# A change to a kernel

A Trainium2 kernel in raw Bass. Each change is traced through the code before it is run; then its result is given, and at the end why.

## The inputs

From the reference program:

~~~python
D_MODEL = 1024
BATCH = 1
SEQ = 1024
DEPTH = 1
N_MEM = 256
D_MIX = D_MODEL
RET_WIDTH = D_MIX // 2
RET_HEADS = 4
RET_HEAD_DIM = RET_WIDTH // RET_HEADS
POOL_WIDTH = D_MIX - RET_WIDTH
POOL_WINDOWS = (2, 4, 8, 16)
POOL_GROUP = POOL_WIDTH // len(POOL_WINDOWS)
IN_COLS = 4 * RET_WIDTH + POOL_WIDTH
CHUNK = 128
ROPE_BASE = 10000.0
XA_HEADS = 4
XA_HEAD_DIM = D_MODEL // XA_HEADS
D_FF = ((8 * D_MODEL // 3 + 255) // 256) * 256
CONV_WIDTH = 3
EPS = 1e-6
DEPTH_2 = 2
N_A_LAYERS = DEPTH_2 // 2
N_B_LAYERS = DEPTH_2 - N_A_LAYERS
HEAD_DIM = 128
GDN_HEADS = D_MODEL // HEAD_DIM
GDN_DK = HEAD_DIM
GDN_DV = HEAD_DIM
GDN_WIDTH = GDN_HEADS * HEAD_DIM
CONV_K = 4
CHUNK_2 = 64
FOX_HEADS = D_MODEL // HEAD_DIM
FOX_WIDTH = FOX_HEADS * HEAD_DIM
Q_BLOCK = 128
_drawn_inputs = setup_inputs
def setup_inputs(seed=0):
    out = dict(first_inputs(seed))
    for name, value in second_inputs(seed + 1).items():
        if name != "x":
            out[name + "_2"] = value
    return out
def setup_inputs(seed=0):
    import zlib
    import numpy as np
    out = dict(_drawn_inputs(seed))
    spreads = {}
    factors = {'ret_gn_g': 5.262,
     'xa_norm_g': 8.0,
     'mem_norm_g': 8.0,
     'ffn_norm_g': 3.037,
     'ffn_conv_b': 6.038,
     'kv_k_norm_2': 3.038,
     'fox_q_norm_2': 4.098}
    for name, (base, spread) in spreads.items():
        noise = np.random.default_rng([zlib.crc32(name.encode()), seed]).standard_normal(out[name].shape)
        drawn = base * np.exp(spread * noise) if base else spread * noise
        out[name] = __import__('jax').numpy.asarray(drawn.astype(out[name].dtype))
    for name, factor in factors.items():
        out[name] = (out[name] * factor).astype(out[name].dtype)
    return out
~~~

## The kernel

This version passes the check below. Parts that the changes do not touch are left out, as marked.

~~~python
import math
from contextlib import ExitStack
import numpy as np
import concourse.bass as bass
from concourse import mybir
F32 = mybir.dt.float32
F32R = mybir.dt.float32r
I32 = mybir.dt.int32
ALU = mybir.AluOpType
ACT = mybir.ActivationFunctionType
AX_X = mybir.AxisListType.X
P = 128
S = 1024
# ... lines 14 to 16 left out
NB = S // P
# ... lines 18 to 31 left out
MASKED = 1e30
# ... lines 33 to 61 left out
        runs = []
        for e, slab in enumerate(slabs[t:t + KT]):
            i = at[slab]
            if runs and i % KT and i == runs[-1][1] + runs[-1][2]:
                runs[-1][2] += 1
            else:
                runs.append([e, i, 1])
        tiles.append(runs)
    return tiles
FO_TURN, FO_SLABS, FO_GROUPS = half_plan(FO_A)
FO_TILES = (len(FO_SLABS) + KT - 1) // KT
T_END = T_FO + FO_TILES
EV_RET, EV_MEM = 0, T_WOUT
EV_XQ = EV_MEM + 2 * KT
EV_FF = EV_XQ + KT
EV_GDN = EV_FF + 2 * PAIRS
EV_GO = EV_GDN + 4 * GDN_HEADS
EV_FOX = EV_GO + KT
EV_FO = EV_FOX + 4 * FOX_HEADS
PART = KT - 2
GO_ORDER = [(m, k) for k in range(KT - 1) for m in range(2)] + [(m, k) for m in range(2, KT) for k in range(KT - 1)]
FINAL = [PART, PART + 1] + list(range(PART))
FO_ORDER = [(0, 0), (0, 1), (1, 0), (1, 1)] + GO_ORDER[4:]
FO_PIECES = slab_pieces(FO_SLABS, FO_ORDER)
VEC_NAMES = (("mix_g", KT), ("mem_g", KT), ("xa_g", KT), ("ffn_g", KT), ("final_g", KT), ("gdn_g", KT),
             ("gdn_post_g", KT), ("kv_g", KT), ("fox_g", KT), ("fox_post_g", KT), ("gn_g", RET_HEADS),
             ("pool_scale", 4), ("o_g", 1), ("kn_g", 1), ("qn_g", 1), ("ff_b", 2 * PAIRS),
             ("ff_w", 3 * 2 * PAIRS), ("gdn_w", CONV_K * 3 * GDN_HEADS), ("inv_freq", 1))
VEC_AT, _n = {}, 0
for _name, _width in VEC_NAMES:
# ... lines 92 to 98 stand in the diff
for _name, _width in CONST_NAMES:
    CONST_AT[_name] = _n
    _n += _width
CONST_COLS = _n
N_AB = 2 * GDN_HEADS
N_SMALL = N_AB + FOX_HEADS
LOG_GAMMA = np.log1p(-np.exp2(-5.0 - np.arange(RET_HEADS)))
RET_DECAY = [float(v) for v in np.exp(LOG_GAMMA * P).astype(np.float32)]
TWO_PI_HI, TWO_PI_MID = 6.28125, 1.9340515136718750e-3
TWO_PI_LO = 2 * math.pi - TWO_PI_HI - TWO_PI_MID
ROUND_MAGIC = 1.5 * 2.0 ** 23
# ... lines 110 to 116 stand in the diff
    c["dmat"] = np.concatenate([np.where(col >= row, np.exp(lg * np.maximum(col - row, 0)), 0.0)
                                for lg in LOG_GAMMA], 1)
    c["xi"] = np.concatenate([np.exp(lg * (col + 1.0)) * np.ones((P, 1)) for lg in LOG_GAMMA], 1)
    c["zeta"] = np.exp(LOG_GAMMA[None, :] * (P - 1 - row))
    c["pool_rcnt"] = np.concatenate([1.0 / np.minimum(np.arange(PAD) + 1, w)[None, :] * np.ones((P, 1))
                                     for w in POOL_WINDOWS], 1)
    return np.concatenate([np.asarray(c[n], np.float32) for n, _ in CONST_NAMES], 1)
def build(nc, w_stream, x_t, mem_t, positions, vecs, rows, small_w, pool_w, consts, x_spill, c_rows, out):
    ctx = ExitStack()
    with ctx:
        def sb(name, shape, dt=F32):
            return ctx.enter_context(nc.sbuf_tensor(name, shape, dt))
        def sem(name):
            return ctx.enter_context(nc.semaphore(name))
        raw = [sb(f"w_raw{i}", [P, KT, P]) for i in range(2)]
        whi = [sb(f"w_hi{i}", [P, KT, P], F32R) for i in range(2)]
        wlo = [sb(f"w_lo{i}", [P, KT, P], F32R) for i in range(2)]
        const = sb("const", [P, CONST_COLS])
        vec = sb("vec", [P, VEC_COLS])
        row = sb("row", [P, N_SMALL])
        poolw = sb("poolw", [P, 4, P])
        small_raw = sb("small_raw", [P, KT, N_SMALL])
        small_hl = sb("small_hl", [P, KT, 2 * N_SMALL], F32R)
        tiny = sb("tiny", [P, 16, 64])
        stat = sb("stat", [P, 32])
        by_head = sb("gdn_cols", [P, 2, 7, NB])
        rn = sb("rstd_cols", [P, 8 * NB])
        state = sb("state", [P, P])
        rhs_r = sb("rhs_r", [P, P])
        v_new = sb("v_new", [P, P])
# ... lines 147 to 177 left out
        X = xres[:, :, :].rearrange("p k s -> p (k s)")
# ... lines 179 to 183 left out
        AT, MT, TI, TT, V_RAW = [X[:, G0 + i * S:G0 + (i + 1) * S] for i in range(5)]
# ... lines 185 to 215 left out
        def cn(name, i=0, width=P):
            at = CONST_AT[name] + i * width
            return const[:, at:at + width]
        def vc(name, i):
            return vec[:, VEC_AT[name] + i:VEC_AT[name] + i + 1]
        def chunks(ap):
            return ap.rearrange("p (n c) -> p n c", c=P)
        def ck(ap, n):
            return ap[:, n * P:(n + 1) * P]
        def over(ap, n):
            return ap.rearrange("p (a c) -> p a c", a=1).broadcast_to([P, n, P])
        ident, ones, triu = cn("ident"), cn("ones"), cn("triu")
# ... lines 228 to 231 left out
        spilled, stored = sem("spilled"), sem("stored")
        w_gained, w_hi_done, w_split = sem("w_gained"), sem("w_hi_done"), sem("w_split")
        small_step, small_split = sem("small_step"), sem("small_split")
        eps_set = sem("eps_set")
        pe_slot = sem("pe_slot")
        tile_out, tile_added = sem("tile_out"), sem("tile_added")
        sq_ready, sq_added = sem("sq_ready"), sem("sq_added")
        norm_mm, norm_root, norm_scaled = sem("norm_mm"), sem("norm_root"), sem("norm_scaled")
        norm_rstd, norm_wide, wide_out = sem("norm_rstd"), sem("norm_wide"), sem("wide_out")
        post_scaled, fin_scaled = sem("post_scaled"), sem("fin_scaled")
        gd_tap3 = sem("gd_tap3")
        h_hi_done, h_lo_done = sem("h_hi_done"), sem("h_lo_done")
        h_free = sem("h_free")
        act_step, dve_step = sem("act_step"), sem("dve_step")
        angles, rope_tab = sem("angles"), sem("rope_tab")
        roped = sem("roped")
        ret_turned, ret_kz, ret_v = sem("ret_turned"), sem("ret_kz"), sem("ret_v")
        ret_scores, ret_probs = sem("ret_scores"), sem("ret_probs")
        ret_kv, ret_states, ret_out = sem("ret_kv"), sem("ret_states"), sem("ret_out")
        y_squared, y_scaled, y_root, y_done = sem("y_squared"), sem("y_scaled"), sem("y_root"), sem("y_done")
        z_gate, y_rstd, y_wide = sem("z_gate"), sem("y_rstd"), sem("y_wide")
        pads_zero, pool_in, pool_mm, pool_y = sem("pads_zero"), sem("pool_in"), sem("pool_mm"), sem("pool_y")
        mem_turned, mem_v = sem("mem_turned"), sem("mem_v")
        xa_scores, xa_max, xa_exp, xa_probs = sem("xa_scores"), sem("xa_max"), sem("xa_exp"), sem("xa_probs")
        xa_turned, xa_pt, xa_out, xa_y = sem("xa_turned"), sem("xa_pt"), sem("xa_out"), sem("xa_y")
        ff_taps, ff_conv, ff_gate, ff_prod = sem("ff_taps"), sem("ff_conv"), sem("ff_gate"), sem("ff_prod")
        act_hi_done, act_lo_done = sem("act_hi_done"), sem("act_lo_done")
        down_mm, down_ev = sem("down_mm"), sem("down_ev")
        gates_mm, gates_out, gates_e, gates_ready = sem("gates_mm"), sem("gates_out"), sem("gates_e"), sem("gates_ready")
        cum_mm, gc_out, gc_diff, gc_ready = sem("cum_mm"), sem("gc_out"), sem("gc_diff"), sem("gc_ready")
        gd_conv, gd_silu, gd_ktok, gd_root = sem("gd_conv"), sem("gd_silu"), sem("gd_ktok"), sem("gd_root")
# ... lines 263 to 269 stand in the diff
        gd_kk, gd_mt, gd_attn_mm, gd_attn = sem("gd_kk"), sem("gd_mt"), sem("gd_attn_mm"), sem("gd_attn")
        gd_kdec, v_turned, gd_vb = sem("gd_kdec"), sem("v_turned"), sem("gd_vb")
        gd_cols, y_summed, gd_o = sem("gd_cols"), sem("y_summed"), sem("gd_o")
        inv_turn, inv_tt = sem("inv_turn"), sem("inv_tt")
        inv_x_mm, inv_x, inv_y_mm, inv_t = sem("inv_x_mm"), sem("inv_x"), sem("inv_y_mm"), sem("inv_t")
        ch_ks, ch_r, ch_vn_mm, ch_vn, ch_s_mm, ch_s = (sem("ch_ks"), sem("ch_r"), sem("ch_vn_mm"), sem("ch_vn"),
                                                       sem("ch_s_mm"), sem("ch_s"))
        fx_turned, fx_sq, fx_root, fx_qk = sem("fx_turned"), sem("fx_sq"), sem("fx_root"), sem("fx_qk")
        fx_v = sem("fx_v")
        share_mm, share_added = sem("share_mm"), sem("share_added")
        c_ready, c_out = sem("c_ready"), sem("c_out")
        fx_s_mm, fx_s, fx_exp, fx_p = sem("fx_s_mm"), sem("fx_s"), sem("fx_exp"), sem("fx_p")
        fx_turn, fx_pt, fx_o, fx_y = sem("fx_turn"), sem("fx_pt"), sem("fx_o"), sem("fx_y")
        fx_rstd, fx_wide, fx_recip = sem("fx_rstd"), sem("fx_wide"), sem("fx_recip")
        out_ready = sem("out_ready")
        RET, GDN, FOX = RET_HEADS, GDN_HEADS, FOX_HEADS
        NMIX, NMEM, NXA, NFF, NFIN, NGDN, NGP, NFOX, NFP = range(9)
        FREE_XA, FREE_XO, FREE_FF, FREE_GO, FREE_FO = [i * (KT - 1) for i in range(1, 6)]
        S_MIX, S_FF, S_GDN, S_GP, S_FOX, S_FP = range(6)
        W_MIX, W_FF, W_GDN, W_FIN, W_GP, W_FOX, W_FP = range(7)
        HMIX, HRET, HMEM, HXA, HXO, HFF, HGDN, HGO, HFOX, HFO = range(10)
        Y_GDN, Y_FOX = RET, RET + GDN
        PLANES_ZERO = 32
        F_MM, F_OUT, F_E, F_READY = 2, 2, 2, 1
        C_MM, C_MOVED = 2, 16
        MIX_HELD = [0, W_MIXED] + [i % 3 for i in range(2, len(MIX_OUT))]
        XO_EARLY = 2 * 2 * (KT - 2)
        XO_HIGH = [(XA_HEADS - 1, 21), (XA_HEADS - 1, 23), (XA_HEADS - 1, 25), (XA_HEADS - 1, 27), (XA_HEADS, 0), (XA_HEADS, 1)]
        XO_LOW = XO_HIGH[0:4] + [(XA_HEADS, 2), (XA_HEADS, 3)]
        XO_STEPS = ((0, 2), (1, 2), (11, 9), (14, 11), (17, 12), (27, 19), (30, 20), (31, XO_EARLY))
        N_GROUPS = 2 * KT * (KT - 1)
        OUT_POOL = 5
        X_BACK = 11
        W_FIRST = 2
        POOL_AT = (36, 46, 60)
        SUM_PE = 4
        SUM_GP = 2
        SQ_FIN, SQ_FOX, SQ_FP = KT * NFIN, KT * NFOX, KT * (NFP + 1)
        ACC = {0: H[:, 2, :], 1: H[:, 3, :]}
        FO_STEPS = ((0, 4), (26, 49), (50, 91), (67, len(FO_GROUPS)))
        GO_FROM, GO_TO = 1, 62
        RET_LAG = {1: 10}
        def xa_at(w):
            late = 1 if w == XA_HEADS else 0
            return 1, 10 + late, 13 + late
        def xo_groups(s):
            for (a, first), (b, last) in zip(XO_STEPS, XO_STEPS[1:]):
                if a <= s <= b:
                    return first + (last - first) * (s - a) // (b - a)
            return 0
        def go_groups(w, s):
            return N_GROUPS * min(max(s - GO_FROM, 0), GO_TO - GO_FROM) // (GO_TO - GO_FROM) if w == GDN else 0
        RISE = {1: 3, 2: 2, 3: 1}
        LEVEL_SLOTS = 3
        def level_at(w):
            return 9 + RISE.get(w, 0)
        def values_at(w):
            return level_at(w) + LEVEL_SLOTS * (len(LEVELS) - 1) + 1
        def chain_at(w):
            return level_at(w) + LEVEL_SLOTS * len(LEVELS)
        def front_at(w):
# ... lines 331 to 336 stand in the diff
            for (a, first), (b, last) in zip(FO_STEPS, FO_STEPS[1:]):
                if a <= s <= b:
                    return first + (last - first) * (s - a) // (b - a)
            return 0
        FO_MM, FO_ADDED = PART + KT - 1, PART
        def fo_units(lo, hi):
            return [(m, c, f) for _, m, k, c, f in FO_GROUPS[lo:hi]
                    if (c == 1 and k == KT - 2 if f is None else k == KT - 1)]
        def rows_of(flat, h):
            return flat.rearrange("(h n) t -> h (n t)", n=NB)[h:h + 1].broadcast_to([P, S])
        def store_rows(engine, flat, src):
            return engine.dma_start(flat.rearrange("(h n) t -> n h t", n=NB), src)
        def half(c):
            return slice(c * HALF, (c + 1) * HALF)
        def half_squares(c, f):
            if (c, f) == (1, KT - 1):
                return N[:, 1, half(1)]
            return gp[f % 2][:, half(1 - c)] if c or f < KT - 2 else N[:, f % 2, half(c)]
        def parts_done(order, lo, hi):
            return [m for m in range(PART) if lo <= 2 * order.index((m, KT - 2)) + 1 < hi]
        def squares(j, k):
            if j == NMIX:
                return ps[k % 2][:, :]
            if j == NMEM:
                return pb[:, (k % 2) * HALF:(k % 2) * HALF + N_MEM]
            if j == NGP:
                return {0: N[:, 0, :], 1: N[:, 1, :], 2: pa, 3: pb, 4: pa, 5: pb, 6: N[:, 0, :], 7: N[:, 1, :]}[k]
            return N[:, 2 + k % 2, :] if j == NXA else N[:, k % 2, :]
        def cols_of_head(h, i, n):
            return by_head[:, h % 2, i:i + n, :].rearrange("p a n -> p (a n)")
# ... lines 367 to 373 left out
        def _(sp):
# ... lines 375 to 388 left out
            for n in range(T_FOX - T_GDN):
# ... lines 390 to 394 left out
                if n == 3:
                    sp.wait_ge(zeroed, 1)
                    sp.dma_start(whole(t_plane), chunks(TI)).then_inc(planes_out, 16)
                    sp.dma_start(whole(tt_plane), chunks(TI)).then_inc(planes_out, 16)
                    sp.wait_ge(rows_moved, 16)
                    sp.wait_ge(planes_out, PLANES_ZERO)
                    sp.dma_start(TI, g_row(0)).then_inc(rows_in, 16)
                if n % 4 == 3 and 0 < n // 4 < GDN:
                    h = n // 4
                    sp.wait_ge(inv_x_mm, len(LEVELS) * h)
                    sp.dma_start(TI, g_row(h)).then_inc(rows_in, 16)
                h = (n - 5) // 4 if n > 5 else 0
                if n == 4 or (n % 4 == 1 and 0 < h < GDN):
# ... lines 408 to 411 left out
                    sp.dma_start(whole(mt_plane), chunks(MT)).then_inc(planes_out, 16)
                    sp.wait_ge(planes_out, PLANES_ZERO + 16 * (h + 1))
                    sp.dma_start(B_MT[:, 0:SQ].rearrange("p (r c) -> p r c", c=BLK), diagonal(mt_plane)).then_inc(diag_in, 16)
                if n == 5 or (n % 4 == 2 and 0 < h < GDN):
# ... lines 416 to 420 left out
                    sp.dma_start(chunks(TI), whole(t_plane)).then_inc(ti_in, 16)
# ... lines 422 to 424 left out
                    sp.dma_start(chunks(TT), whole(tt_plane)).then_inc(tt_in, 16)
# ... lines 426 to 450 left out
        def _(pool):
# ... lines 452 to 457 left out
            def split_slot(t, s, turn, into=None, behind=False):
# ... lines 459 to 463 left out
                nc.gpsimd.tensor_tensor(wlo[d][:, :, :], raw[s][:, :, :], whi[d][:, :, :].bitcast(F32),
                                        ALU.subtract).then_inc(w_split, 1)
# ... lines 466 to 470 left out
            nc.gpsimd.tensor_tensor(wlo[0][:, first, :], raw[0][:, first, :], whi[0][:, first, :].bitcast(F32),
                                    ALU.subtract).then_inc(small_step, 1)
# ... lines 473 to 475 left out
            nc.gpsimd.tensor_tensor(wlo[0][:, others, :], raw[0][:, others, :], whi[0][:, others, :].bitcast(F32),
                                    ALU.subtract).then_inc(w_split, 1)
            pool.wait_ge(w_hi_done, 2)
            nc.gpsimd.tensor_tensor(wlo[1][:, :, :], raw[1][:, :, :], whi[1][:, :, :].bitcast(F32),
                                    ALU.subtract).then_inc(w_split, 1)
            pool.dma_start(H[:, 3, :].bitcast(I32), positions.broadcast_to([P, S])).then_inc(pos_loaded, 16)
            for dst, src in ((const[:, :], consts), (row[:, :], rows.broadcast_to([P, N_SMALL])),
# ... lines 483 to 493 left out
            for c, width in ((0, N_AB), (N_AB, FOX)):
                nc.gpsimd.tensor_tensor(small_hl[:, :, 2 * c + width:2 * (c + width)], small_raw[:, :, c:c + width],
                                        small_hl[:, :, 2 * c:2 * c + width].bitcast(F32), ALU.subtract).then_inc(small_split, 1)
# ... lines 497 to 546 left out
            def fox_split(i, j):
# ... lines 548 to 552 left out
                nc.gpsimd.tensor_tensor(wlo[s][:, :, :], raw[s][:, :, :], whi[s][:, :, :].bitcast(F32),
                                        ALU.subtract).then_inc(w_split, 1)
# ... lines 555 to 562 left out
            for k in range(KT):
                pool.wait_ge(h_hi_done, KT * HFOX + k + 1)
                nc.gpsimd.tensor_tensor(hlo[:, k, :], xres[:, k, :], hhi[:, k, :].bitcast(F32), ALU.subtract).then_inc(h_lo_done, 1)
# ... lines 566 to 580 left out
        def _(pe):
# ... lines 582 to 700 left out
            def half_sums(c):
                pe.wait_ge(sq_added, SQ_FP + KT * (c + 1))
                parts = (N[:, 2, :], N[:, 1, :])[0:1 + c]
                for i, part in enumerate(parts):
                    if i:
                        pe.wait_ge(sq_ready, SQ_FP + 2 * KT)
                    for n in range(4 * c, 4 * c + 4):
                        at = c * HALF + n % 4
                        last = mm(pa[:, at:at + 1], ck(part, n), ones[:, 0:1], start=(i == 0 and n == 4 * c),
                                  stop=(i == c and n == 4 * c + 3))
                last.then_inc(norm_mm, 1)
            def half_spread(c):
                pe.wait_ge(norm_rstd, S_FP + 1 + c)
                for n in range(4 * c, 4 * c + 4):
                    last = nc.tensor.transpose(ck(pa, n), R_TMP[:, n:n + 1].broadcast_to([P, P]), ident)
                last.then_inc(norm_wide, 1)
            def token_sums(dst, src):
                for n in range(NB):
                    last = mm(dst[:, n:n + 1], ck(src, n), ones[:, 0:1], start=True, stop=True)
                return last
            def spread(dst, cols):
                for n in range(NB):
                    last = nc.tensor.transpose(ck(dst, n), cols[:, n:n + 1].broadcast_to([P, P]), ident)
                return last
            def norm_sum(j, width=S):
                pe.wait_ge(sq_added, KT * (j + 1))
                src = N[:, 2, :] if j != NMEM else H[:, 1, 0:N_MEM]
                for c in range(2):
                    w = width // 2
                    last = mm(pa[:, c * w:c * w + w], ones, src[:, c * w:c * w + w], start=True, stop=True)
                last.then_inc(norm_mm, 1)
            def sums(dst, src, done):
                for c in range(2):
                    last = mm(dst[:, c * HALF:(c + 1) * HALF], ones, src[:, c * HALF:(c + 1) * HALF],
                              start=True, stop=True)
                last.then_inc(done, 1)
            def turn8(dst, src, done):
                for n in range(NB):
                    last = nc.tensor.transpose(ck(dst, n), ck(src, n), ident)
# ... lines 740 to 777 left out
            def ret_among(w):
                def at(s):
# ... lines 780 to 788 left out
                    if w:
                        ret_head(w - 1, s - RET_LAG.get(w, 0))
# ... lines 791 to 835 left out
            def xa_turn(g, f):
# ... lines 837 to 839 left out
                for b in range(2):
                    for q in range(4):
                        last = nc.tensor.transpose(pb[:, b * HALF + q * P:b * HALF + (q + 1) * P],
                                                   H[:, 2, q * N_MEM + b * P:q * N_MEM + (b + 1) * P], ident)
# ... lines 844 to 852 left out
            def xa_among(w):
                def at(s):
# ... lines 855 to 857 left out
                    if w == 0 and s == 18:
                        pe.wait_ge(norm_root, NXA + 1)
                        pe.wait_ge(tile_out, EV_MEM + 2 * KT)
                        for b in range(2):
                            for k in range(KT):
                                last = nc.tensor.transpose(ck(ps[b][:, :], k),
                                                           H[:, 2:4, :].rearrange("p a (k m) -> p (a k) m", m=N_MEM)[:, k, b * P:(b + 1) * P],
                                                           ident)
# ... lines 866 to 949 left out
            def narrow_turn(w, src, done):
                for n in range(NB):
                    last = nc.tensor.transpose(pb[:, n * w:(n + 1) * w], ck(src[0:w, :], n), ident[0:w, 0:w])
                last.then_inc(done, 1)
            def gdn_start(s):
# ... lines 955 to 962 left out
                if s == 9:
                    pe.wait_ge(sq_added, SQ_FIN + 2 * KT)
                    for n in range(NB):
                        for j in range(2):
                            last = mm(pa[:, 2 * n + j:2 * n + j + 1], ck(ACC[j], n), ones[:, 0:1], start=False, stop=(n == NB - 1 and j == 1))
# ... lines 968 to 977 left out
                if s == 27:
                    pe.wait_ge(gates_ready, 1)
                    mm(pb[:, 0:64], triu, tiny[:, 5, :], start=True, stop=True)
                    mm(pb[:, 64:128], ones, tiny[:, 5, :], start=True, stop=True).then_inc(cum_mm, 1)
                if s == 30:
                    pe.wait_ge(gc_out, 1)
                    nc.tensor.transpose(pb[0:64, 128:256], tiny[:, 7, :], ident).then_inc(cum_mm, 1)
# ... lines 985 to 1001 left out
            def gdn_front(h, s):
                k, q = H[:, h % 2, :], yt[:, h, :]
                at = front_at(h)
                if s == key_turn_at(h):
# ... lines 1006 to 1010 left out
                    for n in range(NB // 2):
                        last = nc.tensor.transpose(ck(pb, n), ck(k, n), ident)
                    last.then_inc(gd_turned, 1)
                if s == key_turn_at(h) + 3:
                    pe.wait_ge(gd_ktok, 2 * h + 1)
                    for n in range(NB // 2):
                        last = nc.tensor.transpose(ck(pb, n), ck(k, NB // 2 + n), ident)
# ... lines 1018 to 1035 left out
            def gdn_back(g, w, s):
                for l, b in enumerate(LEVELS):
                    at = level_at(w) + LEVEL_SLOTS * l
                    if s == at:
# ... lines 1040 to 1044 left out
                        for n in range(NB):
                            if l < NL - 1:
                                last = mm(pa[:, n * 64:n * 64 + 64], ck(MT, n), even(ck(TI, n), b), start=True, stop=True)
                            else:
                                last = mm(pa[64:P, n * 64:n * 64 + 64], ck(MT, n)[0:64, 64:P], ck(TI, n)[0:64, 0:64],
# ... lines 1050 to 1068 left out
                    if s == at + LEVEL_SLOTS and l < NL - 1:
# ... lines 1070 to 1076 left out
                        turn8(pb, TI, inv_turn)
# ... lines 1078 to 1124 left out
            for i, part in enumerate([N[:, 2, :]] + [squares(NGP, k) for k in range(KT - SUM_GP, KT)]):
                if i:
                    pe.wait_ge(sq_ready, KT * NGP + KT - SUM_GP + i)
                for n in range(NB):
                    last = mm(pa[:, n:n + 1], ck(part, n), ones[:, 0:1], start=(i == n == 0), stop=(i == SUM_GP and n == NB - 1))
# ... lines 1130 to 1132 left out
            def fox_start(s):
# ... lines 1134 to 1146 left out
                if s == 48:
                    pe.wait_ge(wide_out, 4)
                    pe.wait_ge(gates_ready, F_READY + 1)
                    mm(pb[:, 0:64], triu, tiny[:, 11, :], start=True, stop=True)
                    mm(pb[:, 64:128], ones, tiny[:, 11, :], start=True, stop=True).then_inc(cum_mm, 1)
                if s == 52:
                    pe.wait_ge(c_ready, 1)
                    nc.tensor.transpose(pb[0:64, 128:256], tiny[:, 13, :], ident).then_inc(cum_mm, 1)
# ... lines 1155 to 1163 left out
            def fox_turn(g, q, r):
# ... lines 1165 to 1168 left out
                for b in range(4 * r, min(q + 1, 4 * r + 4)):
                    last = nc.tensor.transpose(ck(pb, b - 4 * r), X4(3 + q % 2)[:, b * P:(b + 1) * P], ident)
# ... lines 1171 to 1244 left out
        def _(act):
# ... lines 1246 to 1360 left out
            for w in range(RET + 1):
                g, h = w - 1, w
                for s in range(65):
# ... lines 1364 to 1382 left out
                    s -= RET_LAG.get(w, 0)
                    if s == 0:
# ... lines 1385 to 1387 left out
                        A(K_TOK, pa, ACT.Copy, scale=cn("zeta", g, 1)).then_inc(ret_kz, 1)
# ... lines 1389 to 1527 left out
            def gdn_gates():
                act.wait_ge(gates_mm, 2)
                A(tiny[:, 0:4, :].rearrange("p i x -> p (i x)").rearrange("p (a n c) -> p n a c", a=2, n=NB),
                  pb[:, 0:2 * NB * N_AB].rearrange("p (n a c) -> p n a c", n=NB, a=2), ACT.Copy).then_inc(gates_out, 1)
                act.wait_ge(gates_e, 1)
                done(A(tiny[:, 3, :], tiny[:, 3, :], ACT.Exp, scale=-1.0))
                done(A(tiny[:, 6, :], tiny[:, 6, :], ACT.Exp, scale=-1.0))
                done(A(row[:, 0:GDN], row[:, 0:GDN], ACT.Exp))
                settle()
                A(tiny[:, 3, :], tiny[:, 3, :], ACT.Ln, bias=1.0).then_inc(gates_e, 1)
            def gdn_decays():
                act.wait_ge(cum_mm, 1)
                A(tiny[:, 7, :], pb[:, 0:64], ACT.Copy)
                A(tiny[:, 8, :], pb[:, 64:128], ACT.Copy).then_inc(gc_out, 1)
            def gdn_decay_exps():
                act.wait_ge(gc_diff, 1)
                A(tiny[:, 9, :], tiny[:, 9, :], ACT.Exp)
                A(tiny[:, 8, :], tiny[:, 8, :], ACT.Exp)
                A(tiny[:, 10, :], tiny[:, 7, :], ACT.Exp).then_inc(gc_out, 1)
            def gdn_rows():
                act.wait_ge(cum_mm, 2)
                A(XB[0:64, 0:P], pb[0:64, P:2 * P], ACT.Copy).then_inc(g_out, 1)
                act.wait_ge(g_out, 1)
                store_rows(act, g_rows, XB[0:64, 0:P]).then_inc(rows_moved, 16)
            NL = len(LEVELS)
            def gdn_tile(h, j):
                n = 3 * h + j
                act.wait_ge(tile_out, EV_GDN + 4 * h + j + 1)
                if j == 3:
                    A(H[:, 2 + h % 2, :], H[:, 2 + h % 2, :], ACT.Silu).then_inc(z_gate, 1)
                    return
                if j == 0 and h >= 2:
                    act.wait_ge(ch_s_mm, NB * (h - 1))
                if j == 2 and h:
                    act.wait_ge(v_turned, h)
                A(gdn_dst(h, j), (GP0, GP1)[n % 2][:, 3:3 + S], ACT.Copy,
                  scale=vc("gdn_w", (3 * 3 + GDN_TILE[j]) * GDN + h)).then_inc(gd_tap3, 1)
            def hi_y(k):
                if k < KT - 1:
                    act.wait_ge(h_free, FREE_GO + k + 1)
                else:
                    act.wait_ge(pe_slot, T_GO)
                act.wait_ge(y_done, Y_GDN + k + 1)
                A(hhi[:, k, :], yt[:, k, :], ACT.Copy).then_inc(h_hi_done, 1)
            def gdn_silu(h, j):
                act.wait_ge(gd_conv, 3 * h + j + 1)
                A(gdn_dst(h, j), gdn_dst(h, j), ACT.Silu).then_inc(gd_silu, 1)
            def gdn_front(h, s):
                at = front_at(h)
                if s in (20 if h >= 4 else 16, beside(h, 34), 49, 64):
# ... lines 1578 to 1584 stand in the diff
                    act.wait_ge(gd_turned, 3 * h + 1)
                    if h == 0:
                        act.wait_ge(rows_moved, 16)
                    A(XB, pb[:, half(0)], ACT.Square).then_inc(gd_sq, 1)
                    if h:
                        act.wait_ge(ch_r, NB * (h - 1) + NB // 2)
                    A(N[:, 3, half(0)], pb[:, half(0)], ACT.Copy).then_inc(gd_ktok, 1)
                if s == key_turn_at(h) + 3:
                    act.wait_ge(gd_turned, 3 * h + 2)
                    act.wait_ge(gd_ss, 3 * h + 1)
                    A(XB, pb[:, half(0)], ACT.Square).then_inc(gd_sq, 1)
                if s == key_turn_at(h) + 9:
                    if h:
                        act.wait_ge(ch_r, NB * h)
                    A(N[:, 3, half(1)], pb[:, half(0)], ACT.Copy).then_inc(gd_ktok, 1)
                if s == (beside(h, 43) if h else 44):
                    gdn_silu(h, 1)
                if s == at + 6:
                    act.wait_ge(n1_in, 16 * (h + 1))
                    A(N[:, 1, :], N[:, 1, :], ACT.Exp).then_inc(gd_growth, 1)
                if s == at + 9:
                    act.wait_ge(gd_turned, 3 * h + 3)
                    A(pa, pa, ACT.Square).then_inc(gd_sq, 1)
            def head_root(h, i):
                act.wait_ge(gd_ss, 3 * h + (2 if i == K_NORM else 3))
                ss = by_head[:, h % 2, i, :]
                A(ss, ss, ACT.Sqrt, bias=eps[:, 0:1]).then_inc(gd_root, 1)
            def gdn_back(g, w, s):
                if s == 2:
                    head_root(g, Q_NORM)
# ... lines 1615 to 1622 left out
                for l in range(NL):
# ... lines 1624 to 1627 left out
                    if s == level_at(w) + LEVEL_SLOTS * l + 1 and l == NL - 1:
                        act.wait_ge(inv_y_mm, NL * (g + 1))
                        A(chunks(TT)[0:64, :, 64:P], pa[0:64, HALF:S].rearrange("p (n c) -> p n c", c=64),
# ... lines 1631 to 1719 left out
            def fox_gates():
                act.wait_ge(gates_e, F_E + 1)
                done(A(tiny[:, 3, :], tiny[:, 3, :], ACT.Exp, scale=-1.0))
                settle()
                A(tiny[:, 3, :], tiny[:, 3, :], ACT.Ln, bias=1.0).then_inc(gates_e, 1)
# ... lines 1725 to 1729 left out
            for w in range(FOX + 1):
                g, h = w - 1, w
                for s in range(65):
                    if w == FOX - 1 and s in range(51, 64, 2):
                        hi_y((s - 51) // 2)
                    if w == 0 and s == 33:
# ... lines 1736 to 1739 left out
                        A(tiny[:, 0:2, :].rearrange("p a (n c) -> p n a c", n=NB),
# ... lines 1741 to 1811 left out
        def _(dve):
# ... lines 1813 to 1837 left out
            def lo_part(p, k, src, dst_hi, dst_lo):
                dve.wait_ge(h_hi_done, KT * p + k + 1)
                V.tensor_tensor(dst_lo[:, k, :], src, dst_hi[:, k, :].bitcast(F32), ALU.subtract).then_inc(h_lo_done, 1)
# ... lines 1841 to 1861 left out
            for k in range(KT):
                dve.wait_ge(h_hi_done, KT * HMIX + k + 1)
                V.scalar_tensor_tensor(hlo[:, k, :], xres[:, k, :], vc("mix_g", k), hhi[:, k, :].bitcast(F32), ALU.mult,
                                       ALU.subtract).then_inc(h_lo_done, 1)
# ... lines 1866 to 1874 left out
            done(V.tensor_scalar(yt[:, 4, :], yt[:, 4, :], ROUND_MAGIC, ROUND_MAGIC, ALU.add, ALU.subtract))
# ... lines 1876 to 1894 left out
            def rope(h, j):
# ... lines 1896 to 1902 left out
                if j == 0:
# ... lines 1904 to 1906 left out
                    done(V.tensor_tensor(chunks(N[:, 0, :]), chunks(x), over(cn("xi", h), NB), ALU.mult))
            def ret_head(g, s):
                if s == 0:
# ... lines 1910 to 1912 left out
                    V.tensor_tensor(chunks(V_TOK), chunks(pb), by_token(chunks(pb), R_H), ALU.mult).then_inc(ret_v, 1)
                if s == 3:
                    dve.wait_ge(ret_scores, g + 1)
                    settle()
                    V.tensor_tensor(chunks(P_TOK), chunks(pa), over(cn("dmat", g), NB), ALU.mult).then_inc(ret_probs, 1)
# ... lines 1918 to 1928 left out
                if s == 14:
                    dve.wait_ge(y_squared, g + 1)
                    V.tensor_reduce(R_O, chunks(N[:, 1, :]), AX_X, ALU.add).then_inc(y_summed, 1)
# ... lines 1932 to 1945 left out
            def pool(j, win):
# ... lines 1947 to 1958 left out
                done(V.scalar_tensor_tensor(POOLED[:, PAD:], src[:, 2 * PAD:], 1.0 / win, POOL_U[:, 2 * PAD:], ALU.mult, ALU.subtract))
                done(V.tensor_tensor(POOLED[:, 0:PAD], src[:, PAD:2 * PAD], cn("pool_rcnt", j, PAD), ALU.mult))
                settle()
                V.tensor_tensor(POOLED[:, 0:PAD], POOLED[:, 0:PAD], POOL_U[:, PAD:2 * PAD], ALU.subtract).then_inc(pool_in, 1)
            for w in range(RET + 1):
                g, h = w - 1, w
                for s in range(69):
                    if g >= 0:
                        ret_head(g, s - RET_LAG.get(w, 0))
# ... lines 1968 to 2001 left out
            def mem_low(i):
                t = T_WOUT + i
                dve.wait_ge(w_hi_done, t + 1)
                V.tensor_tensor(wlo[MIX_HELD[i]][:, :, :], raw[t % 2][:, :, :], whi[MIX_HELD[i]][:, :, :].bitcast(F32),
                                ALU.subtract).then_inc(w_split, 1)
            def lo_xa(k):
                dve.wait_ge(h_hi_done, KT * HXA + k + 1)
                V.scalar_tensor_tensor(hlo[:, k, :], xres[:, k, :], vc("xa_g", k), hhi[:, k, :].bitcast(F32), ALU.mult,
                                       ALU.subtract).then_inc(h_lo_done, 1)
# ... lines 2011 to 2064 left out
            def lo_ffn(k):
                dve.wait_ge(h_hi_done, KT * HFF + k + 1)
                V.scalar_tensor_tensor(hlo[:, k, :], xres[:, k, :], vc("ffn_g", k), hhi[:, k, :].bitcast(F32), ALU.mult,
                                       ALU.subtract).then_inc(h_lo_done, 1)
# ... lines 2069 to 2117 left out
            def act_low(i, b, j):
                dve.wait_ge(act_hi_done, 2 * i + (j + 1))
                V.tensor_tensor(act_lo[:, 2 * b + j, :], H[:, 2 * j, :], act_hi[:, 2 * b + j, :].bitcast(F32),
                                ALU.subtract).then_inc(act_lo_done, 1)
# ... lines 2122 to 2167 left out
            def lo_gained(k):
                dve.wait_ge(h_hi_done, KT * HGDN + k + 1)
                V.scalar_tensor_tensor(hlo[:, k, :], xres[:, k, :], both_g[:, k:k + 1], hhi[:, k, :].bitcast(F32), ALU.mult,
                                       ALU.subtract).then_inc(h_lo_done, 1)
# ... lines 2172 to 2193 left out
            V.memset(TI, 0.0).then_inc(zeroed, 1)
# ... lines 2195 to 2208 left out
            def t3(i):
                return tiny[:, i, :].rearrange("p (n h) -> p n h", h=8)
            def bias_row(at):
                return row[:, at:at + 8].rearrange("p (a h) -> p a h", a=1).broadcast_to([P, NB, 8])
            def gdn_gates():
                ab = tiny[:, 0:2, :].rearrange("p a c -> p (a c)").rearrange("p (n c) -> p n c", c=N_AB)
                dve.wait_ge(gates_out, 2)
                done(V.tensor_tensor(tiny[:, 0:2, :], tiny[:, 0:2, :], tiny[:, 2:4, :], ALU.add))
# ... lines 2217 to 2222 left out
                V.scalar_tensor_tensor(tiny[:, 3, :], tiny[:, 2, :], -1.0, tiny[:, 2, :], ALU.mult, ALU.max).then_inc(gates_e, 1)
            def gdn_log_decays():
                dve.wait_ge(gates_e, 2)
                done(V.scalar_tensor_tensor(tiny[:, 4, :], tiny[:, 2, :], 0.0, tiny[:, 3, :], ALU.max, ALU.add))
                done(V.tensor_scalar(tiny[:, 6, :], tiny[:, 6, :], 1.0, None, ALU.add))
                settle()
                done(V.reciprocal(tiny[:, 6, :], tiny[:, 6, :]))
                settle()
                V.scalar_tensor_tensor(t3(5), t3(4), -1.0, bias_row(0), ALU.mult, ALU.mult).then_inc(gates_ready, 1)
            def gdn_decays():
                dve.wait_ge(gc_out, 1)
                V.tensor_tensor(tiny[:, 9, :], tiny[:, 8, :], tiny[:, 7, :], ALU.subtract).then_inc(gc_diff, 1)
            def gdn_growth():
                dve.wait_ge(gc_out, 2)
                V.tensor_scalar(tiny[:, 10, :], tiny[:, 10, :], -1.0, None, ALU.mult).then_inc(gc_ready, 1)
# ... lines 2238 to 2297 left out
                        settle()
                        for a in range(n):
                            prod = B_PROD[:, a * cube:(a + 1) * cube].rearrange("p (i j k) -> p i j k", j=b, k=b)
                            done(V.tensor_reduce(dst[:, a], prod, AX_X, ALU.add))
                settle()
                V.tensor_copy(B_T.rearrange("p (r c) -> p r c", c=BLK),
                              B_TT[:, 0:SQ].rearrange("p (r c) -> p c r", c=BLK)).then_inc(diag_inv, 1)
            def key_cols(h):
                dve.wait_ge(gd_root, 2 * h + 1)
                r_k = by_head[:, h % 2, R_K, :]
                done(V.reciprocal(r_k, by_head[:, h % 2, K_NORM, :]))
                settle()
                done(V.tensor_tensor(by_head[:, h % 2, BETA_RK, :], t3(6)[:, :, h], r_k, ALU.mult))
                done(V.tensor_tensor(by_head[:, h % 2, DECAY_RK, :], t3(9)[:, :, h], r_k, ALU.mult))
                settle()
                V.scalar_tensor_tensor(by_head[:, h % 2, BETA_RK2, :], by_head[:, h % 2, BETA_RK, :], -1.0, r_k, ALU.mult,
                                       ALU.mult).then_inc(gd_cols, 1)
            def query_cols(h):
                dve.wait_ge(gd_root, 2 * h + 2)
                r_q = by_head[:, h % 2, R_Q, :]
                done(V.reciprocal(r_q, by_head[:, h % 2, Q_NORM, :]))
                settle()
                V.tensor_scalar(r_q, r_q, GDN_DK ** -0.5, None, ALU.mult).then_inc(gd_cols, 1)
            def token_totals(cols, src):
                return V.tensor_reduce(cols, chunks(src), AX_X, ALU.add)
            def gdn_front(h, s):
                at = front_at(h)
                if s in (16, beside(h, 33), 48, 64):
                    gdn_tile(h, s // 16 - 1)
                for i in range(3):
                    if s == beside(h, (27 if h >= 4 else 24) - 3 * i):
# ... lines 2329 to 2340 stand in the diff
                        token_totals(by_head[:, h % 2, K_NORM, NB // 2 * f:NB // 2 * (f + 1)], XB).then_inc(gd_ss, 1)
                if s == key_turn_at(h) + (7 if h else 8):
                    key_cols(h)
# ... lines 2344 to 2357 stand in the diff
                        dve.wait_ge(ch_s_mm, NB * h)
                    for n in range(NB):
                        last = V.scalar_tensor_tensor(ck(AT, n), ck(pb, n), by_head[:, h % 2, R_K, n:n + 1], ck(TI, n), ALU.mult,
                                                      ALU.mult)
                    last.then_inc(gd_attn, 1)
                if s == at + 10:
                    block_inverses(h)
                    dve.wait_ge(gd_sq, 3 * h + 3)
                    token_totals(by_head[:, h % 2, Q_NORM, :], pa).then_inc(gd_ss, 1)
            def gdn_back(g, w, s):
                if s in (1, 3, 5):
                    tap(g, 2, (5 - s) // 2)
                if s == (4 if w < GDN else level_at(w) + 4):
                    query_cols(g)
                for l, b in enumerate(LEVELS):
                    at = level_at(w) + LEVEL_SLOTS * l
                    if s == at:
                        dve.wait_ge(inv_x_mm, NL * g + l + 1)
                        if l == NL - 1:
                            V.tensor_copy(XB[64:P, :], pa[64:P, 0:HALF]).then_inc(inv_x, 1)
                            continue
                        mask = cn("levels", l, P // 2).rearrange("p (a c) -> p a c", a=1).broadcast_to([P, NB, P // 2])
                        V.tensor_tensor(XB.rearrange("p (n c) -> p n c", c=P // 2),
                                        pa[:, 0:HALF].rearrange("p (n c) -> p n c", c=P // 2), mask, ALU.mult).then_inc(inv_x, 1)
                    if s == at + 1 and l < NL - 1:
                        dve.wait_ge(inv_y_mm, NL * g + l + 1)
                        if l:
                            dve.wait_ge(inv_turn, (NL - 1) * g + l)
                        V.tensor_tensor(even(TI, b), even(TI, b), pa[:, HALF:S].rearrange("p (a b) -> p a b", b=b),
                                        ALU.add).then_inc(inv_t, 1)
                if s == values_at(w):
                    dve.wait_ge(v_turned, g + 1)
                    dve.wait_ge(gd_kdec, g + 1)
                    V.tensor_tensor(chunks(N[:, 3, :]), chunks(pb), by_token(chunks(pb), by_head[:, g % 2, K_NORM, :]),
# ... lines 2392 to 2400 left out
                if s >= at and (s - at) // 3 < NB:
                    n = (s - at) // 3
                    u, col = NB * g + n, n * GDN + g
                    if (s - at) % 3 == 0 and n:
                        dve.wait_ge(ch_vn_mm, u)
                        dve.wait_ge(ch_ks, (NB - 1) * g + n)
                        V.scalar_tensor_tensor(rhs_r[:, :], pa[:, 0:P], tiny[:, 10, col:col + 1], ck(N[:, 3, :], n), ALU.mult,
                                               ALU.add).then_inc(ch_r, 1)
                    if (s - at) % 3 == 2:
# ... lines 2410 to 2412 left out
                        else:
                            dve.wait_ge(ch_s, u)
                            V.scalar_tensor_tensor(state[:, :], state[:, :], tiny[:, 8, col:col + 1], pa[:, P:2 * P], ALU.mult,
# ... lines 2416 to 2498 left out
            def fox_gates():
# ... lines 2500 to 2504 left out
                done(V.tensor_tensor(tiny[:, 0, :], tiny[:, 0, :], tiny[:, 1, :], ALU.add))
# ... lines 2506 to 2510 left out
                V.scalar_tensor_tensor(tiny[:, 3, :], tiny[:, 2, :], -1.0, tiny[:, 2, :], ALU.mult, ALU.max).then_inc(gates_e, 1)
                dve.wait_ge(gates_e, F_E + 2)
                V.scalar_tensor_tensor(tiny[:, 11, :], tiny[:, 2, :], 0.0, tiny[:, 3, :], ALU.min, ALU.subtract).then_inc(gates_ready, 1)
# ... lines 2514 to 2526 left out
            def fox_max(g, q):
# ... lines 2528 to 2535 left out
                done(V.scalar_tensor_tensor(sc[:, last:last + P], pa[:, last:last + P], r_q, ck(X4(2), q), ALU.mult, ALU.subtract))
                if q:
                    done(V.scalar_tensor_tensor(sc[:, 0:last], pa[:, 0:last], r_q, X4(1)[:, 0:last], ALU.mult, ALU.subtract))
# ... lines 2539 to 2584 left out
            def half_lo(c):
                dve.wait_ge(h_hi_done, KT * HFO + KT + c)
                V.tensor_tensor(hlo[:, KT - 1, half(c)], yt[:, KT - 1, half(c)], hhi[:, KT - 1, half(c)].bitcast(F32),
                                ALU.subtract).then_inc(h_lo_done, 1)
# ... lines 2589 to 2600 left out
            for w in range(FOX + 1):
                g, h = w - 1, w
                for s in range(65):
# ... lines 2604 to 2636 left out
                    for j in range(2):
                        if s == 4 * j + (43 if h else 45):
# ... lines 2639 to 2641 left out
                            done(V.tensor_reduce(R_QK[:, NB * j:NB * (j + 1)], chunks(N[:, j, :]), AX_X, ALU.add))
# ... lines 2643 to 2651 left out
                    if s == 53:
# ... lines 2653 to 2655 left out
                        V.tensor_tensor(chunks(X4(0)), chunks(pb), by_token(chunks(pb), R_H), ALU.mult).then_inc(fx_v, 1)
                    if s == 58:
                        dve.wait_ge(rows_moved, C_MOVED + 16 * (h + 2))
                        done(V.tensor_tensor(chunks(X4(2)), chunks(X4(1)), over(cn("future"), NB), ALU.add))
# ... lines 2660 to 2674 left out
def kernel(**inputs):
    from concourse import bacc
    from concourse.bass_utils import run_bass_kernel_spmd
    a = {name: np.asarray(value) for name, value in inputs.items()}
    def tiles(w):
        return w.reshape(w.shape[0] // P, P, -1, P).transpose(2, 1, 0, 3)
    def by_head(w, order):
        blocks = w.reshape(KT, P, KT, P)
        slabs = np.stack([blocks[k, :, m] for m, k in order + [(m, KT - 1) for m in FINAL]], 1)
# ... lines 2684 to 2695 left out
    mix_out = np.stack([(w_out if kind == "x" else xa_kv)[m] for kind, m in MIX_OUT])
# ... lines 2697 to 2710 left out
    vecs["inv_freq"] = np.exp(-math.log(10000.0) * (np.arange(P) % 64) * 2 / RET_DH).astype(np.float32)
    arrays = {
        "w_stream": np.concatenate(stream),
# ... lines 2714 to 2716 left out
        "vecs": np.concatenate([cols(vecs[name]) for name, _ in VEC_NAMES], 1),
        "rows": np.concatenate([a["gdn_a_log_2"][0], a["gdn_dt_bias_2"][0], a["kv_forget_bias_2"]]).reshape(1, N_SMALL),
        "small_w": np.concatenate([a["gdn_w_in_2"][0][:, 4 * D:], a["kv_w_2"][:, 2 * D:]], 1)
# ... lines 2720 to 2723 left out
    arrays = {name: np.ascontiguousarray(v) for name, v in arrays.items()}
# ... lines 2725 to 2732 left out
~~~

## The check

Each version is built for the chip and then run in the instruction-level simulator with its race detector on. The run must end, and the outputs must be finite and agree with the reference within bounds. A version can fail by a data race, a semaphore race, a deadlock, NaN or inf, wrong values, a read of memory that it has not written, or a refusal by the build. The simulator fills memory that was never written with NaN and refuses most reads of bytes that still belong to an earlier tile.

## Change 1, to the kernel above

~~~diff
--- before.py
+++ after.py
@@ -92,7 +92,7 @@
     VEC_AT[_name] = _n
     _n += _width
 VEC_COLS = _n
-CONST_NAMES = (("ident", P), ("triu", P), ("ones", P), ("causal", P), ("future", P),
+CONST_NAMES = (("ident", P), ("triu", P), ("ones", P), ("past", P), ("future", P),
                ("levels", P // 2 * len(LEVELS)), ("dmat", P * RET_HEADS),
                ("xi", P * RET_HEADS), ("zeta", RET_HEADS), ("pool_rcnt", PAD * 4))
 CONST_AT, _n = {}, 0
@@ -110,7 +110,7 @@
 def shape_constants():
     i = np.arange(P)
     row, col = i[:, None], i[None, :]
-    c = {"ident": row == col, "triu": row <= col, "ones": np.ones((P, P)), "causal": row <= col,
+    c = {"ident": row == col, "triu": row <= col, "ones": np.ones((P, P)), "past": MASKED * (row > col),
          "future": MASKED * (col > row)}
     c["levels"] = np.concatenate([((row // (2 * b) == col // (2 * b)) & (row // b % 2 == 1))[:, i // b % 2 == 0]
                                   for b in LEVELS], 1)
@@ -263,7 +263,7 @@
         gd_turned, gd_sq, gd_ss = sem("gd_turned"), sem("gd_sq"), sem("gd_ss")
         g_out, rows_moved = sem("g_out"), sem("rows_moved")
         zeroed, planes_out = sem("zeroed"), sem("planes_out")
-        rows_in, gd_diff, gd_exp, gd_causal = sem("rows_in"), sem("gd_diff"), sem("gd_exp"), sem("gd_causal")
+        rows_in, gd_diff, gd_exp = sem("rows_in"), sem("gd_diff"), sem("gd_exp")
         n1_in, gd_growth, gd_qg = sem("n1_in"), sem("gd_growth"), sem("gd_qg")
         diag_in, diag_inv = sem("diag_in"), sem("diag_inv")
         t_out, tt_out, ti_in, tt_in = sem("t_out"), sem("tt_out"), sem("ti_in"), sem("tt_in")
@@ -331,6 +331,7 @@
             return chain_at(w) + 3 * NB if w else 45
         def beside(w, s):
             return s + RISE.get(w, 0) % 3
+        DIFF_AT = ({27: (0, NB)}, {24: (0, 3), 27: (3, 6), 30: (6, NB)}, {38: (0, NB)})
         def key_turn_at(w):
             return chain_at(w) + 15 if w else 36
         def fo_groups(s):
@@ -1578,7 +1579,7 @@
                     gdn_tile(h, s // 16 - 1)
                 if s == (beside(h, 28 if h >= 4 else 25) if h else 32):
                     gdn_silu(h, 0)
-                if s == (beside(h, 29) if h else 40):
+                if s == ((38 if h >= 4 else beside(h, 29)) if h else 40):
                     act.wait_ge(gd_diff, h + 1)
                     A(TI, TI, ACT.Exp).then_inc(gd_exp, 1)
                 if s == key_turn_at(h):
@@ -2329,12 +2330,13 @@
                         tap(h, 0, i)
                     if s == beside(h, 42 - 3 * i):
                         tap(h, 1, i)
-                if s == (beside(h, 27) if h else 38):
-                    dve.wait_ge(rows_in, 16 * (h + 1))
-                    for n in range(NB):
-                        col = n * GDN + h
-                        last = V.tensor_scalar(ck(TI, n), ck(TI, n), tiny[:, 7, col:col + 1], 0.0, ALU.subtract, ALU.min)
-                    last.then_inc(gd_diff, 1)
+                for n in range(*DIFF_AT[min(h // 4, 1) if h else 2].get(s if h >= 4 or h == 0 else s - RISE[h] % 3, (0, 0))):
+                    if n == 0:
+                        dve.wait_ge(rows_in, 16 * (h + 1))
+                    col = n * GDN + h
+                    diff = V.scalar_tensor_tensor(ck(TI, n), ck(TI, n), tiny[:, 7, col:col + 1], cn("past"), ALU.subtract, ALU.min)
+                    if n == NB - 1:
+                        diff.then_inc(gd_diff, 1)
                 for f in range(2):
                     if s == key_turn_at(h) + (1 + 3 * f if h else 1 + f):
                         dve.wait_ge(gd_sq, 3 * h + f + 1)
@@ -2344,14 +2346,11 @@
                 if s == at:
                     dve.wait_ge(gd_kk, h + 1)
                     dve.wait_ge(gd_cols, 2 * h + 1)
-                    dve.wait_ge(gd_causal, h + 1)
+                    dve.wait_ge(gd_exp, h + 1)
                     for n in range(NB):
                         last = V.scalar_tensor_tensor(ck(MT, n), ck(pa, n), by_head[:, h % 2, BETA_RK2, n:n + 1], ck(TI, n), ALU.mult,
                                                       ALU.mult)
                     last.then_inc(gd_mt, 1)
-                if s == (beside(h, 30) if h else 42):
-                    dve.wait_ge(gd_exp, h + 1)
-                    V.tensor_tensor(chunks(TI), chunks(TI), over(cn("causal"), NB), ALU.mult).then_inc(gd_causal, 1)
                 if s == at + 5:
                     dve.wait_ge(gd_attn_mm, h + 1)
                     if h:
~~~

### Trace

1. The hunks in order.
 - `CONST_NAMES`: "causal" becomes "past", same width P, same column place.
 - `shape_constants`: the 0/1 matrix `row <= col` becomes `MASKED * (row > col)`.
 - Semaphores: `gd_causal` goes.
 - `DIFF_AT`: three slot tables for the difference step.
 - ACT `gdn_front`: the Exp of `TI` moves to slot 38 for h >= 4.
 - DVE `gdn_front`: `tensor_scalar(subtract, min 0.0)` becomes `scalar_tensor_tensor(subtract, min cn("past"))`, spread over slots; `gd_diff` is raised at n = 7.
 - DVE, at `s == at`: the wait on `gd_causal` becomes a wait on `gd_exp`.
 - DVE: the `TI * causal` block is removed.

2. The constant table. `c["past"]` is built under the name that `CONST_NAMES` now lists, so the final concatenate finds it. `CONST_COLS` is unchanged, so `const` does not grow. The int-or-bool matrix times 1e30 is a float array and fits fp32. The printed users of "causal" were the definition and the removed block. "past" is loaded by the same `const` DMA as "ident". Closed.

3. The slots. NB is 1024 / 128 = 8.
 - Head 0: index 2, `{38: (0, NB)}`, the whole range at s = 38. Exp is at 40 and the `MT` step at 45.
 - Head 1: index 0, and the key is `s - RISE[1] % 3` = s - 0, so s = 27. Head 2: s - 2, so s = 29. Head 3: s - 1, so s = 28. These equal `beside(h, 27)`, and Exp stays at `beside(h, 29)`.
 - Heads 4 to 7: n = 0..2 at 24, 3..5 at 27, 6..7 at 30. Each n occurs once.
 - `RISE[h]` is read only for h = 1, 2, 3, where it has keys, because the conditional expression takes `s` otherwise.
 No chunk is missed or done twice.

4. Semaphores. Each head raises `gd_diff` once, at n = 7, so ACT's `gd_diff >= h + 1` holds: head 0 gives 1, head 4 gives 5, head 7 gives 8. Does that single increment cover the earlier chunks of the same head? They are earlier DVE instructions; the Trainium skill describes ScalarE and VectorE queues as strict FIFO, and the old code also raised once for eight instructions. The three-slot split only puts other DVE work between them. `gd_exp` is raised once per head by ACT, and DVE waits `gd_exp >= h + 1` before reading `TI` for `MT`. No printed wait on `gd_causal` remains.

5. Can the earlier slot 24 touch `TI` too soon? The first trip waits `rows_in >= 16 * (h + 1)`; the sync queue issues that load after `inv_x_mm >= len(LEVELS) * h`, hence after the previous head's last printed level matmul that reads `TI`. The chunks at 27 and 30 come after that same wait in program order. The guards of the sync queue's weight slots are among the left-out lines 390 to 394, so that part of the stall picture is not decided here. The printed order shows no cycle: DVE waits for the row DMA, ACT waits for DVE at 38, and DVE waits for ACT at `at`.

6. The new operand. `scalar_tensor_tensor` takes `ck(TI, n)` [128, 128], the pointer scalar `tiny[:, 7, col:col + 1]` and `cn("past")` [128, 128], all fp32 in SBUF. All start at partition 0, so the quadrant hazard that the Trainium skill gives for two SBUF inputs does not arise. `tiny[:, 7, :]` is written by ACT in `gdn_decays`, as before. Legal.

7. The arithmetic. The form is (in0 op0 scalar) op1 in1; the file's own `tiny[:, 2, :], -1.0, tiny[:, 2, :], ALU.mult, ALU.max` is |x| by that order. So the result is min(TI - g_p, past). `TI` holds the cumulative log decay g_t along columns, from `g_row(h)`, and `tiny[:, 7, col]` holds g_p for partition p.
 - col >= row: past = 0, so min(g_t - g_p, 0), as before.
 - col < row: past = +1e30, so min(g_t - g_p, 1e30) = g_t - g_p.
 Does the second line mask? A masked entry needs a large negative exponent. A positive 1e30 under `min` bounds nothing. "future" has the same sign, but its printed use adds it into `X4(2)`, which is then subtracted; here no subtraction follows.

8. The sign of that difference. `tiny[:, 5, :]` is `t3(4) * -1.0 * bias_row(0)`. `t3(4)` is max(x, 0) plus the Ln term, a softplus, and `row[:, 0:GDN]` has been through Exp, so each step is negative. `mm(..., triu, tiny[:, 5, :])` sums within the 128-token chunk, so g falls with t. For col < row, g_t - g_p is positive. The old clamp at 0 held Exp at 1 there, and `causal` then zeroed it. Now `A(TI, TI, ACT.Exp)` gives exp of a positive number. For row 127, column 0 the exponent is the decay accumulated over 127 tokens.

9. Is the wrong triangle dropped later? `AT` is `ck(pb, n) * R_K * ck(TI, n)`, whose only printed mask is `TI`. `MT` is likewise `ck(pa, n) * BETA_RK2 * ck(TI, n)`. The "levels" mask in `gdn_back` acts after the matmul of `MT` with `TI`, on its output. In the outputs that this mask keeps, finite junk in that triangle would meet zeros of the inverse, but inf times 0 is NaN inside the contraction. `AT` has no printed later guard. So attention takes in future tokens with factors above one. The values are wrong on every schedule.

10. Finite or not? fp32 exp overflows past about 88.7, an average decay of 0.7 per token over 127 tokens. The draws of `gdn_a_log_2` and `gdn_dt_bias_2` are not printed. With exp(a_log) multiplying a softplus in eight heads, some head reaching that is likely. Below it, exponents above about 44 already overflow fp32 when a quantity of that size is squared for a norm. Inf, then NaN from inf times zero, is more likely than merely wrong finite numbers, though the latter remains possible.

11. Weighing. Slots, counts, operands and orders close on the printed lines. The mask has the wrong sign for `min`: the exponent of the forbidden triangle is neither clamped nor masked, certain on every schedule. The first expected sign is a non-finite value from that Exp or from the products and matmuls it feeds; finite wrong output is the second possibility.

Verdict before the run: it produces NaN or inf (chance of passing: 3 in 100).

### Result

The version produced NaN or inf.

~~~text
NonfiniteError: dt.float32@xres_set+4102:[[8192, 128], [1, 1024]]_acted has 9305 nonfinite elements, 7.099151611328125%
~~~

## Trying a fix

Step 7 found the sign fault, and step 10 its overflow. The message's 9305 of 128 x 1024 elements fit overflow in `A(TI, TI, ACT.Exp)`, that `xres_set+4102` is `TI` being likely. "past" must be -1e30 where row > col.

~~~diff
--- before.py
+++ after.py
@@ -111,5 +111,5 @@
     i = np.arange(P)
     row, col = i[:, None], i[None, :]
-    c = {"ident": row == col, "triu": row <= col, "ones": np.ones((P, P)), "past": MASKED * (row > col),
+    c = {"ident": row == col, "triu": row <= col, "ones": np.ones((P, P)), "past": -MASKED * (row > col),
          "future": MASKED * (col > row)}
     c["levels"] = np.concatenate([((row // (2 * b) == col // (2 * b)) & (row // b % 2 == 1))[:, i // b % 2 == 0]
~~~

With the negated table `min` gives -1e30 where col < row, so Exp writes 0 as the removed product did; elsewhere the bound is -0.0, the old clamp. Widths, counts and order stay. The remaining risk is a second fault hidden by the NaN: the earlier DVE wait at slot 24 or the later Exp at 38 against left-out lines. The printed order shows no such fault. Chance of passing: 93 in 100.

The patched version passed the check.

The run confirms that the sign of "past" was the only fault the check met, and that the slots 24 and 38, whose waits partly lie in left-out lines, hold there. It does not show which head overflowed; the patched version was not run on a chip. The patch cures the fault with the same order and gives up nothing: the fused mask, the three-slot split and the removed `gd_causal` all stay. "past" has no second printed use to mend.

## Why change 1 failed

The rule comes from the code: in every entry that is to be masked, the bound in `min` has to be so far below zero that Exp of it is 0. In the passing kernel two lines protected the forbidden triangle: the clamp at 0.0 held Exp at 1 there, and the product with `causal` then made it 0. The change put both duties on one table.

A chip would be harmed as well: the unmasked triangle enters `MT` and `AT` with factors above one. Whether a chip's Exp gives inf for a large finite input was not run.

The trace in hindsight. Steps 7 and 8 decided it: the sign under `min`, then the positive exponent; both hold. Step 10 rested on unprinted values of `gdn_a_log_2` and `gdn_dt_bias_2`; the result settles that doubt, since values did become non-finite, and if the named view is `TI`, the Exp output itself overflowed before any product or norm was needed. The threshold recounts: 88.7 / 127 is 0.698 per token, stated as 0.7. Step 5 left the sync queue's unprinted lines open; the patched version has the same slots and waits and passed, so the check raised nothing there.

To carry over. When a clamp and a later 0/1 mask are fused into one `min` with a constant table, evaluate both triangles by hand: under `min` the masked entries need a large negative number. Where the table holds a large positive one instead, the raw exponent goes through, and its sign and size decide whether Exp overflows.
